# A change to a kernel

A Trainium2 kernel in raw Bass. Each change is traced through the code before it is run; then its result is given, and at the end why.

## The inputs

From the reference program:

~~~python
D_MODEL = 1024
BATCH = 1
SEQ = 1024
DEPTH = 1
DEC_BATCH = 8
DEC_SEQ = 4
PAST_LEN = 8192
PAGE_SIZE = 128
MIX_WIDTH = D_MODEL
POOL_WIDTH = MIX_WIDTH // 2
CONV_WIDTH = MIX_WIDTH - POOL_WIDTH
POOL_WINDOWS = (2, 4, 8, 16)
N_POOL_GROUPS = len(POOL_WINDOWS)
POOL_GROUP = POOL_WIDTH // N_POOL_GROUPS
POOL_STATE = max(POOL_WINDOWS) - 1
CONV_KERNEL = 31
CONV_STATE = CONV_KERNEL - 1
N_IN = POOL_WIDTH + 2 * CONV_WIDTH
PEER_HEADS = 8
PEER_KEY_DIM = 256
PEER_HALF = PEER_KEY_DIM // 2
N_KEYS = 128
N_EXPERTS = N_KEYS * N_KEYS
PEER_TOPK = 16
PEER_BLOCK = 128
N_MOD = 6
EPS = 1e-6
kernel_name = 'hybrid_pool_conformer_peer_adaln_step'
_drawn_inputs = setup_inputs
def setup_inputs(seed: int = 0) -> dict:
    key = jax.random.key(seed)
    ks = jax.random.split(key, 24)
    f32 = jnp.float32
    nrm = lambda k, shp, s: (jax.random.normal(k, shp, f32) * s).astype(f32)
    D = D_MODEL
    return {
        'x_prompt': nrm(ks[0], (BATCH, SEQ, D), 1.0),
        'x_sample': nrm(ks[1], (DEC_BATCH, DEC_SEQ, D), 1.0),
        'state_pool': nrm(ks[2], (DEPTH, DEC_BATCH, POOL_STATE, POOL_WIDTH), 1.0),
        'state_conv': nrm(ks[3], (DEPTH, DEC_BATCH, CONV_STATE, CONV_WIDTH), 0.5),
        'c_prompt': nrm(ks[4], (BATCH, D), 1.0),
        'c_sample': nrm(ks[5], (DEC_BATCH, D), 1.0),
        'w_ada': nrm(ks[6], (DEPTH, D, N_MOD * D), 0.5 * D ** -0.5),
        'b_ada': nrm(ks[7], (DEPTH, N_MOD * D), 0.02),
        'g_norm1': 1.0 + nrm(ks[8], (DEPTH, D), 0.05),
        'g_norm2': 1.0 + nrm(ks[9], (DEPTH, D), 0.05),
        'w_in': nrm(ks[10], (DEPTH, D, N_IN), D ** -0.5),
        'b_in': nrm(ks[11], (DEPTH, N_IN), 0.02),
        'w_pool': nrm(ks[12], (DEPTH, N_POOL_GROUPS, POOL_GROUP, POOL_GROUP), POOL_GROUP ** -0.5),
        'pool_scale': 1.0 + nrm(ks[13], (DEPTH, POOL_WIDTH), 0.1),
        'conv_w': nrm(ks[14], (DEPTH, CONV_KERNEL, 1, CONV_WIDTH), CONV_KERNEL ** -0.5),
        'conv_b': nrm(ks[15], (DEPTH, CONV_WIDTH), 0.02),
        'ln_g': 1.0 + nrm(ks[16], (DEPTH, CONV_WIDTH), 0.05),
        'ln_b': nrm(ks[17], (DEPTH, CONV_WIDTH), 0.02),
        'w_out': nrm(ks[18], (DEPTH, MIX_WIDTH, D), MIX_WIDTH ** -0.5),
        'b_out': nrm(ks[19], (DEPTH, D), 0.02),
        'w_query': nrm(ks[20], (DEPTH, D, PEER_HEADS * PEER_KEY_DIM), D ** -0.5),
        'sub_keys': nrm(ks[21], (DEPTH, PEER_HEADS, 2, N_KEYS, PEER_HALF), PEER_HALF ** -0.5),
        'u_table': nrm(ks[22], (DEPTH, N_EXPERTS, D), D ** -0.5),
        'v_table': nrm(ks[23], (DEPTH, N_EXPERTS, D), PEER_HEADS ** -0.5),
        'g_final': 1.0 + nrm(jax.random.fold_in(key, 99), (D,), 0.05),
    }
def setup_inputs(seed=0):
    import zlib
    import numpy as np
    out = dict(_drawn_inputs(seed))
    spreads = {}
    factors = {'g_norm2': 4.178,
     'b_in': 2.816,
     'pool_scale': 2.735,
     'conv_b': 8.0,
     'ln_g': 6.482,
     'ln_b': 21.447,
     'b_out': 6.887}
    for name, (base, spread) in spreads.items():
        noise = np.random.default_rng([zlib.crc32(name.encode()), seed]).standard_normal(out[name].shape)
        drawn = base * np.exp(spread * noise) if base else spread * noise
        out[name] = __import__('jax').numpy.asarray(drawn.astype(out[name].dtype))
    for name, factor in factors.items():
        out[name] = (out[name] * factor).astype(out[name].dtype)
    return out
~~~

## The kernel

This version passes the check below. Parts that the changes do not touch are left out, as marked.

~~~python
from contextlib import ExitStack
import concourse.bass as bass
from concourse import mybir
F32 = mybir.dt.float32
U32 = mybir.dt.uint32
ALU = mybir.AluOpType
ACT = mybir.ActivationFunctionType
AX = mybir.AxisListType.X
P = 128
D = 1024
KC = D // P
T = 1024
NB = T // P
NS = 8
TS = 4
S = NS * TS
# ... lines 17 to 20 left out
PS = 15
CK = 31
CS = CK - 1
GW = G * P
EPS = 1e-6
H = 8
K = 16
NKEY = 128
# ... lines 29 to 38 stand in the diff
LAST = NB - 1
SB = NB
GROUPS = [[0, 1], [2, 3, 4], [5, 6, 7, SB]]
# ... lines 42 to 48 stand in the diff
HK = KC // 2
def group_tiles(g):
    out = [("in", g, m, h) for m in range(3) for h in range(2)]
    out += [("out", g, n, i, h) for n in range(len(PASSES[g])) for i in range(2) for h in range(2)]
    return out + [("q", g, q, h) for q in range(PARTS) for h in range(2)]
# ... lines 54 to 64 left out
NTH = [sum(1 for j in range(i) if PLACE[j] == PLACE[i]) for i in range(len(TILES))]
# ... lines 66 to 68 left out
def rows(b):
    return P if b < NB else S
SCORES = [(0, 0), (1, 0), (2, 0), (0, 1), (1, 1), (2, 1), (3, 0), (3, 1)]
SCORES += [(part, b) for bs in GROUPS[1:] for part in range(PARTS) for b in bs]
SCORE_NO = {x: i for i, x in enumerate(SCORES)}
TOPS = [(part, b) for b in range(NB + 1) for part in range(PARTS)]
TOP_NO = {x: i for i, x in enumerate(TOPS)}
def query_steps(g):
    out = []
    for part in range(PARTS):
# ... lines 79 to 82 left out
        out.append(("s", part, bs[-1]))
# ... lines 84 to 86 left out
def top_steps(todo):
    out = []
    for i, x in enumerate(todo):
# ... lines 90 to 99 stand in the diff
    for i, b in enumerate(bs):
        out += [("xn", b)] + ([("gap", 2)] if i else []) + [("x", a) for a in bs[i - 1:i]]
    out += [("gap", 1), ("x", bs[-1])]
    out += [("gap", 2)] if SB in bs else []
# ... lines 104 to 106 left out
    out += [("mean", g), ("gap", 4 if g == 1 else 1), ("centre", g), ("gap", 1), ("square", g), ("gap", 1), ("var", g), ("gap", 1), ("silu", g), ("gap", 1)]
    for n, bl in enumerate(PASSES[g]):
        out += [("out", b, n, i, h) for i in range(2) for h in range(2) for b in bl]
        for b in bl:
            out += [("gap", 1 if b != SB else 3), ("add", b)]
        for b in bl:
            if b != SB:
                out += [("gap", 1), ("norm", b)]
        out += [("gap", 2)] + [("turn2", b) for b in bl if b != SB]
        if SB in bl:
            out += [("gap", 3), ("norm", SB), ("gap", 2), ("turn2", SB)]
# ... lines 118 to 120 left out
def lay_out():
    slots = [[] for _ in range((NB + 1) * NCH)]
    load = [0] * len(slots)
    scored = {}
    def cost(i):
        if i[0] in COST_BLOCK:
            return COST_BLOCK[i[0]] * sum(rows(b) for b in GROUPS[i[1]]) / P
        return COST.get(i[0], 0) / (2 if i[0] == "q" and i[2] == SB else 1)
    def fill(items, at, room):
        last = at
        for i in items:
            if i[0] == "gap":
                at = max(at, last + i[1])
# ... lines 134 to 140 stand in the diff
            last = at
            if i[0] == "s":
                scored["last"], scored[i[1:]] = at, at + 1
                for h in range(2):
                    slots[at + h].append(("best", *i[1:], h))
        return at
    def spread(items, s0, s1):
        n = sum(1 for i in items if i[0] == "top")
        at, last = float(s0), s0
        for i in items:
            if i[0] == "gap":
                at = max(at, last + i[1])
                continue
# ... lines 154 to 165 stand in the diff
            steps += [("state_out", s) for s in range(4)]
        at = fill(steps, at, ROOM[g])
    spread(top_steps([(part, 0) for part in range(1, PARTS)]), 0, 18)
    slots[5] += [("exp", 0, 0), ("nrm", 0, 0)]
    last = 0
    for b in range(1, NB + 1):
        last = spread(top_steps([(part, b) for part in range(PARTS)]), max(last, 24 + 30 * (b - 1)), min(24 + 30 * b, NB * NCH - 3))
    return slots
def build(nc, x_prompt, x_sample, state_pool, state_conv, c_prompt, c_sample, w_ada, b_ada, g_norm1, g_norm2,
# ... lines 175 to 178 left out
    mod_dram = nc.dram_tensor("mod_scratch", [12, P, P], F32, kind="Internal").ap()
    with ExitStack() as ctx:
        def sb(name, shape, dt=F32):
            return ctx.enter_context(nc.sbuf_tensor(name, shape, dt))
        def sem(name):
            return ctx.enter_context(nc.semaphore(name))
        ps = [ctx.enter_context(nc.psum_tensor(f"bank{i}", [P, HALF], F32)) for i in range(8)]
# ... lines 186 to 188 left out
        ident = sb("ident", [P, P])
# ... lines 190 to 216 left out
        BX = PS - 1
# ... lines 218 to 251 left out
        gate = sb("gate", [P, RING, H, K])
        eidf = sb("eidf", [P, 3, H * K])
        eid = sb("eid", [P, RING, H * K], U32)
        eids = sb("eids", [P, PK], U32)
        eidt = sb("eidt", [P, RING, P], U32)
        dot = sb("dot", [P, 2, H * K])
        act_w = sb("act_w", [P, H * K])
        actt = sb("actt", [P, P])
        XB, XW = 24, 280
        s_two = dring[:, :, :].rearrange("p (i a) k -> p i a k", i=2)
        act_x = sb("act_x", [P, 2, 4, XW])
# ... lines 263 to 300 left out
        c_in, par_in, wp_in, key_in, bada_in, g2_in, gfin_in = (
            sem(n) for n in ("c_in", "par_in", "wp_in", "key_in", "bada_in", "g2_in", "gfin_in"))
        w_at = [sem(f"w_at{i}") for i in range(len(places))]
        xr_in = [sem(f"xr_in{i}") for i in range(2)]
        bout0_in, gt1_in, mod2_in = (sem(n) for n in ("bout0_in", "gt1_in", "mod2_in"))
        bout_in, gt1s_in, mod2s_in, gt2_in, h2_in, y_in = (
            sem(n) for n in ("bout_in", "gt1s_in", "mod2s_in", "gt2_in", "h2_in", "y_in"))
        u_in = [sem(f"u_in{i}") for i in range(NU)]
        v_in = [sem(f"v_in{i}") for i in range(NV)]
        mod_stored = [sem(f"mod_stored{i}") for i in range(2)]
        mod_last = sem("mod_last")
        x1_stored = [sem(f"x1_stored{i}") for i in range(2)]
        h2_stored = [sem(f"h2_stored{i}") for i in range(2)]
        st_stored, y_stored = sem("st_stored"), sem("y_stored")
        const_ready, csil_ready, ct_ps, ct_ready, par_ps, par_ready, key_ps, key_ready, wp_ready = (
            sem(n) for n in ("const_ready", "csil_ready", "ct_ps", "ct_ready", "par_ps", "par_ready", "key_ps", "key_ready", "wp_ready"))
        mod_ps, mod_taken, modt_ps, modt_ready = (sem(n) for n in ("mod_ps", "mod_taken", "modt_ps", "modt_ready"))
        bada_zero, x_zero = sem("bada_zero"), sem("x_zero")
        xss, xstd, xn_ready, xt_ps, xt_taken, xs_ready = (
            sem(n) for n in ("xss", "xstd", "xn_ready", "xt_ps", "xt_taken", "xs_ready"))
        proj_ps, sig_ready, glu_done, hp_ready = (sem(n) for n in ("proj_ps", "sig_ready", "glu_done", "hp_ready"))
        diag_ready, diag_used, conv_taken, box_ready, pool_ps, pool_taken, head_ready = (
            sem(n) for n in ("diag_ready", "diag_used", "conv_taken", "box_ready", "pool_ps", "pool_taken", "head_ready"))
        mean_ps, xc_ready, sq_ready, var_ps, lnstd_ready, yn_ready, cm_ready = (
            sem(n) for n in ("mean_ps", "xc_ready", "sq_ready", "var_ps", "lnstd_ready", "yn_ready", "cm_ready"))
        zs_ps, zs_ready, new_ready, st_ps, st_ready = (sem(n) for n in ("zs_ps", "zs_ready", "new_ready", "st_ps", "st_ready"))
        mix_ps, x1_ready, ss_done, std_done, h2_ready, h2_ps, h2t_ready = (
# ... lines 328 to 340 stand in the diff
        def best(part, b):
            if b < 2:
                return sv[:, :, :], si[:, :, :]
            q = TOP_MEM[b]
            m = tops[:, part] if q == 4 else s_mem[:, q].rearrange("p a m -> p (a m)").rearrange("p (r v k) -> p r v k", r=PARTS, v=2)[:, part]
            return m[:, 0].rearrange("p (a k) -> p a k", a=4), m[:, 1].bitcast(U32).rearrange("p (a k) -> p a k", a=4)
        def norm_tile(b):
            return h2[:, b] if b < 2 else xr_at("x1", b)[0:rows(b)]
        def cols(b):
            i = GROUPS[GROUP_OF[b]].index(b)
            return i * P, rows(b)
        def h2_cols(b):
            return h2t[3] if b == SB else h2t[GROUPS[GROUP_OF[b]].index(b)]
        def pair(b):
            return PAIR[GROUPS[GROUP_OF[b]].index(b) % 2]
        def q_bank(b):
            return ps[2 + GROUPS[GROUP_OF[b]].index(b)]
# ... lines 358 to 373 left out
        XUSE = []
# ... lines 375 to 378 left out
        for s_, todo in enumerate(steps):
            for step in todo:
# ... lines 381 to 387 left out
                elif kind == "add":
                    transfers[s_ + 1].append(("x1", step[1]))
                    if step[1] == LAST:
                        transfers[s_ + 1].append(("gt1",))
                elif kind == "norm":
                    transfers[s_ + 2].append(("h2", step[1]))
                    if step[1] == LAST:
                        transfers[s_ + 2].append(("mod2",))
                elif kind == "turn2" and step[1] < LAST:
                    transfers[s_ + 1].append(("xr", XNO["x1", step[1]] + 2))
                elif kind == "state_out":
                    transfers[s_ + 1].append(("state", step[1]))
        transfers[12].append(("mod",))
# ... lines 401 to 406 left out
            h = t[-1] * HK * P
            return w[0, h:h + HK * P, n * HALF:(n + 1) * HALF].rearrange("(k p) n -> p k n", p=P)
# ... lines 409 to 415 stand in the diff
            k, m = (n - V_LAST) % (NV + NU), (n - V_LAST) // (NV + NU)
            if k < NV:
                return v_ring[:, k], v_in[k], V_LAST // NV + m
            return u_ring[:, k - NV], u_in[k - NV], U_ALL // NU + m
        def mod_row(eng, out, n, r, count, ready):
            src = mod_dram[2 * n:2 * n + 2].rearrange("n (j q) c -> q n j c", q=S)[r]
            eng.dma_start(out.rearrange("p (n j c) -> p n j c", n=2, j=4), src.unsqueeze(0).broadcast_to([count, 2, 4, P])).then_inc(ready, 16)
# ... lines 423 to 429 left out
        def _(sp):
# ... lines 431 to 434 left out
            def xr_load(i):
                use, b = XUSE[i]
                if i >= 2:
                    was, a = XUSE[i - 2]
# ... lines 439 to 454 left out
                else:
                    src = x_prompt[0, b * P:(b + 1) * P, :] if b < NB else x_sample.rearrange("b t d -> (b t) d")
                    sp.dma_start(xr[0:rows(b), i % 2], src).then_inc(xr_in[i % 2], 16)
# ... lines 458 to 460 left out
            def x1_store(b):
# ... lines 462 to 464 left out
                sp.dma_start(x1_dram[b * P:b * P + rows(b), :], xr_at("x1", b)[0:rows(b)]).then_inc(x1_stored[b % 2], 16)
            def h2_store(b):
# ... lines 467 to 469 left out
                sp.dma_start(h2_dram[b, 0:rows(b)], norm_tile(b)).then_inc(h2_stored[b % 2], 16)
# ... lines 471 to 476 left out
            def y_load(b):
                sp.wait_ge(x1_stored[b % 2], 16 * (b // 2 + 1))
                sp.dma_start(y[:, :], x1_dram[b * P:(b + 1) * P, :]).then_inc(y_in, 16)
            def y_store(b):
                sp.wait_ge(y_ready, b + 1)
                sp.dma_start(y_prompt[0, b * P:(b + 1) * P, :], y[:, :]).then_inc(y_stored, 16)
                sp.wait_ge(y_stored, (b + 1) * 16)
# ... lines 484 to 492 left out
            def state_store(s):
# ... lines 494 to 498 left out
                else:
                    for b in range(NS):
                        if s == 2:
                            sp.dma_start(pool_sample[0, b, PS - TS:PS, :], st_out[b * TS:(b + 1) * TS, 2]).then_inc(st_stored, 16)
                        else:
                            sp.dma_start(conv_sample[0, b, CS - TS:CS, :], st_out[b * TS:(b + 1) * TS, 3]).then_inc(st_stored, 16)
# ... lines 505 to 522 left out
            for row, n_rows, src in ((0, 12, b_in), (12, 4, conv_b), (16, 4, ln_g), (20, 4, ln_b), (24, 4, pool_scale), (28, 8, g_norm1)):
                sp.dma_start(prow[row:row + n_rows, :], src[0].rearrange("(c p) -> c p", p=P)).then_inc(par_in, 16)
# ... lines 525 to 547 left out
            sp.dma_start(pool_sample[0, :, 0:PS - TS, :], state_pool[0, :, TS:PS, :]).then_inc(st_stored, 16)
            sp.dma_start(conv_sample[0, :, 0:CS - TS, :], state_conv[0, :, TS:CS, :]).then_inc(st_stored, 16)
            for s, todo in enumerate(transfers):
                for t in todo:
# ... lines 552 to 564 left out
                        sample_mod2()
                    elif t[0] == "mod":
                        last_modulations()
# ... lines 568 to 576 stand in the diff
                sp.dma_start(y[j * S:j * S + NS, :], x1_dram[T:NT, :].rearrange("(r j) d -> j r d", j=TS)[j]).then_inc(y_in, 16)
                sp.dma_start(mod2[j * S:j * S + NS, GT2].rearrange("p (n j c) -> p n j c", n=2, j=4),
                             mod_dram[10:12].rearrange("n (j q) c -> q n j c", q=S)[1:NR]).then_inc(gt2_in, 16)
            sp.wait_ge(y_ready, NB + 1)
            for j in range(TS):
                sp.dma_start(y_sample[:, j, :], y[j * S:j * S + NS, :]).then_inc(y_stored, 16)
            sp.wait_ge(y_stored, NB * 16 + TS * 16)
            sp.wait_ge(st_stored, 16 * (4 + 2 * NS))
        @block.gpsimd
        def _(pool):
# ... lines 587 to 589 left out
            pool.memset(ident[:, :], 0.0)
            pool.drain()
            pool.affine_select(out=ident[:, :], in_=ident[:, :], compare_op=ALU.not_equal, fill=1.0, base=0,
# ... lines 593 to 637 left out
            def u_fetch(b, k):
                n = b * P + k
                if k % PK == 0:
                    if b < NB:
                        pool.wait_ge(found, TOP_NO[k // PK, b] + 1)
                    else:
                        pool.wait_ge(fold_ready, 1)
                if n >= NU:
                    pool.wait_ge(u_free, n - NU + 1)
                col = eid[:, b % RING, k:k + 1] if b < NB else eids[:, k:k + 1]
                pool.indirect_dma_start(u_ring[:, n % NU], None, u_table[0], bass.IndirectOffsetOnAxis(ap=col, axis=0)
# ... lines 649 to 658 stand in the diff
                    pool.wait_ge(v_free, n - NV - NU + 1)
# ... lines 660 to 666 stand in the diff
            for p in range(NB + 1):
                for c in range(NCH):
# ... lines 669 to 678 stand in the diff
            for i in range(S):
                v_fetch(NB, i)
        @block.scalar
        def _(act):
            act.wait_ge(c_in, 32)
            act.activation(csil, csil, ACT.Silu).then_inc(csil_ready, 1)
            def diagonals(g, c, q):
                if g == NG - 1 and c == 0 and q == 0:
                    act.wait_ge(s_used, PARTS * len(GROUPS[1]))
# ... lines 688 to 690 left out
                for j in range(4 * q, min(4 * q + 4, CK)):
                    last = act.activation(diag_at(g, c, j), ident[:, :], ACT.Copy, scale=cw[:, j, c:c + 1])
# ... lines 693 to 759 left out
            def query(part, b):
# ... lines 761 to 764 left out
                act.activation(qt[:, i % 2, :, 0:n], q_bank(b)[:, 0:4 * n].rearrange("p (a t) -> p a t", a=4), ACT.Copy).then_inc(qt_ready, 1)
            def take_scores(part, b):
                act.wait_ge(s_ps, SCORE_NO[part, b] + 1)
                if SCORE_NO[part, b] >= 2 * PARTS + 2:
                    act.wait_ge(s_used, SCORE_NO[part, b] - 2 * PARTS - 1)
                act.activation(s_at(part, b), ps[7][:, :].rearrange("p (a m) -> p a m", a=4), ACT.Copy).then_inc(s_taken, 1)
            def softmax(part, b):
                act.wait_ge(top_ready, TOP_NO[part, b] + 1)
                g = gate[:, b % RING, 2 * part:2 * part + 2, :]
                act.activation(g, g, ACT.Exp).then_inc(exp_ready, 1)
            def state_rows(s):
                act.wait_ge(st_ps, s + 1)
                n = (PS, CS, S, S)[s]
                act.activation(st_out[0:n, s], ps[2 + s % 2][0:n, :], ACT.Copy).then_inc(st_ready, 1)
            def gelu(b, part):
# ... lines 780 to 803 stand in the diff
            def next_tile(*used):
                i = tile_after(*used)
# ... lines 806 to 808 left out
            def keys(i):
                act.wait_ge(key_ps, i + 1)
                act.activation(keyt[:, 4 * i:4 * i + 4, :], ps[7 - i % 2][:, :].rearrange("p (a m) -> p a m", a=4), ACT.Copy).then_inc(key_ready, 1)
# ... lines 812 to 821 left out
            for m in (0, 2):
# ... lines 823 to 827 left out
                if m == 0:
# ... lines 829 to 835 left out
                    act.activation(wpn[:, :, :], wpn[:, :, :], ACT.Copy, scale=-1.0).then_inc(wp_ready, 1)
# ... lines 837 to 850 left out
            for part, b in SCORES[:2 * PARTS]:
                if (part, b) == (0, 1):
                    h2_root(1)
                    h2_columns(1)
                query(part, b)
# ... lines 856 to 867 stand in the diff
                        gelu(NB, 0)
                    for step in steps[p * NCH + c]:
# ... lines 870 to 909 left out
                            take_scores(*step[1:])
                        elif kind == "exp":
# ... lines 912 to 920 stand in the diff
            def modulation(n):
                dve.wait_ge(mod_ps, 2 * n + 2)
# ... lines 923 to 929 left out
                if n in (8, 9):
                    dve.drain()
                    last = dve.scalar_tensor_tensor(out=m, in0=m, scalar=1.0, in1=g2q[:, n - 8], op0=ALU.add, op1=ALU.mult)
                last.then_inc(mod_taken, 1)
            def norm_x(b):
                n = rows(b)
                x, s = xr_at("x", b)[0:n], sst[0:n, b % 2]
                xr_wait(dve, "x", b)
                dve.tensor_tensor_reduce(scratch[0:n, :], x, x, 1.0, 0.0, ALU.mult, ALU.add, s[:, 0:1]).then_inc(xss, 1)
# ... lines 939 to 941 left out
                dve.tensor_scalar(x, x, s[:, 2:3], None, ALU.mult).then_inc(xn_ready, 1)
# ... lines 943 to 949 left out
            def sample_columns():
                t0, n = cols(SB)
                dve.wait_ge(xt_taken, SB + 1)
# ... lines 953 to 977 left out
            def boxes(g):
                dve.wait_ge(hp_ready, g * G + G)
                todo = [(box_a, box_b, zp, BX + prompt_cols(g))]
# ... lines 981 to 1012 left out
            def scale(g):
# ... lines 1014 to 1018 left out
                dve.tensor_tensor(m, m, rs[:, 0:n].unsqueeze(1).broadcast_to([P, G, n]), ALU.mult).then_inc(yn_ready, 1)
            def add_x(b):
# ... lines 1021 to 1033 left out
                dve.tensor_tensor_reduce(scratch[0:n, :], x, x, 1.0, 0.0, ALU.mult, ALU.add, nst[0:n, b % 2, 0:1]).then_inc(ss_done, 1)
# ... lines 1035 to 1077 left out
            def key_numbers(a):
                shape = [P, 2, K, K]
                dve.tensor_tensor(hot[:, :, :, :], fhalff[:, :, a * K:(a + 1) * K].unsqueeze(3).broadcast_to(shape),
                                  iota[:, :].unsqueeze(1).unsqueeze(1).broadcast_to(shape), ALU.is_equal)
                dve.drain()
                dve.tensor_tensor(hot[:, :, :, :], hot[:, :, :, :], sif[:, a:4:2, :].unsqueeze(2).broadcast_to(shape), ALU.mult)
# ... lines 1084 to 1086 left out
            def piece(part, b, i):
                g = gate[:, b % RING, 2 * part:2 * part + 2, :]
                where = slice(part * PK, (part + 1) * PK)
# ... lines 1090 to 1092 left out
                elif i == 1:
                    key_top(part, b, 1)
                    key_top(part, b, 2)
# ... lines 1096 to 1101 stand in the diff
                    pair_top(part, b, 1)
                    dve.tensor_scalar(fhalf[:, :, 0:K], fpos[:, :, :], 4, None, ALU.logical_shift_right)
                    dve.tensor_scalar(fhalf[:, :, K:2 * K], fpos[:, :, :], K - 1, None, ALU.bitwise_and)
                    dve.drain()
                    dve.tensor_copy(fhalff[:, :, :], fhalf[:, :, :])
                elif i == 4:
                    dve.tensor_tensor(g, fv[:, :, :], fv[:, :, 0:1].broadcast_to([P, 2, K]), ALU.subtract)
                    dve.drain().then_inc(top_ready, 1)
                    key_numbers(0)
                else:
                    key_numbers(1)
                    e = eidf[:, b % 3, where]
                    dve.scalar_tensor_tensor(out=e.rearrange("p (a k) -> p a k", a=2),
                                             in0=keyno[:, 0], scalar=float(NKEY), in1=keyno[:, 1], op0=ALU.mult, op1=ALU.add)
                    dve.drain()
                    dve.tensor_copy(eid[:, b % RING, where], e)
                    dve.drain().then_inc(found, 1)
            def normalise(part, b):
                g = gate[:, b % RING, 2 * part:2 * part + 2, :]
                dve.wait_ge(exp_ready, TOP_NO[part, b] + 1)
                dve.tensor_reduce(fsum[:, 0:2], g, AX, ALU.add)
                dve.drain()
                dve.reciprocal(fsum[:, 0:2], fsum[:, 0:2])
# ... lines 1125 to 1134 stand in the diff
                    for c in range(G):
                        last = dve.tensor_copy(new_rows[:, a, c].rearrange("p (b t) -> p b t", b=NS), z[:, c, :, n:n + TS])
                last.then_inc(new_ready, 1)
            def chunk(b, c):
# ... lines 1139 to 1141 left out
                for j in range(CH):
                    k = c * CH + j
                    n = b * P + k
                    dve.wait_ge(u_in[n % NU], 16 * (n // NU + 1))
# ... lines 1146 to 1158 stand in the diff
                        part, where = slice(q * S, (q + 1) * S), slice(q * PK, (q + 1) * PK)
                        dve.tensor_tensor(act_w[part, where], dot[part, b % 2, 0:PK],
                                          gate[part, b % RING, 2 * q:2 * q + 2, :].rearrange("p h k -> p (h k)"), ALU.mult)
                dve.drain().then_inc(act_ready, 1)
            def finish(b):
                dve.wait_ge(v_free, P * (b + 1) if b < NB else P * NB + S)
                dve.wait_ge(gfin_in, 16)
                dve.wait_ge(gt2_in, 16 if b < NB else 16 * (1 + TS))
                for i in range(2):
                    dve.tensor_tensor(scratch[:, i * HALF:(i + 1) * HALF], acc[i][:, :], mod2[:, GT2, i * HALF:(i + 1) * HALF], ALU.mult)
                dve.drain().then_inc(acc_free, 1)
                dve.wait_ge(y_in, 16 * (b + 1 if b < NB else NB + TS))
                dve.tensor_tensor(y[:, :], y[:, :], scratch[:, :], ALU.add)
                dve.drain()
                dve.tensor_tensor_reduce(scratch[:, :], y[:, :], y[:, :], 1.0, 0.0, ALU.mult, ALU.add, st[:, 2:3]).then_inc(fin_ss, 1)
                dve.wait_ge(fin_std, b + 1)
                dve.reciprocal(st[:, 5:6], st[:, 3:4])
                dve.drain()
                dve.scalar_tensor_tensor(out=y[:, :], in0=y[:, :], scalar=st[:, 5:6], in1=gfin, op0=ALU.mult, op1=ALU.mult).then_inc(y_ready, 1)
                dve.drain()
# ... lines 1179 to 1194 left out
            dve.scalar_tensor_tensor(out=modt[:, 1], in0=m[:, KC:2 * KC, 0:NR], scalar=1.0, in1=g1t.unsqueeze(2).broadcast_to([P, KC, NR]),
                                     op0=ALU.add, op1=ALU.mult).then_inc(modt_ready, 1)
# ... lines 1197 to 1211 left out
            for p in range(NB + 1):
                for c in range(NCH):
# ... lines 1214 to 1216 left out
                    for step in steps[slot] if slot >= 0 else []:
# ... lines 1218 to 1241 left out
                        elif kind == "top":
                            piece(*step[1:])
# ... lines 1244 to 1265 stand in the diff
            def tile(*t):
                i = TILE_NO[t]
# ... lines 1268 to 1280 left out
            def modulation_turned(n):
                pe.wait_ge(mod_taken, n + 1)
                pe.transpose(ps[6][:, n * P:(n + 1) * P], modst[:, n % 2], ident[:, :]).then_inc(modt_ps, 1)
# ... lines 1284 to 1412 left out
            def scores(part, b):
# ... lines 1414 to 1419 left out
                for a in range(4):
                    if b < NB:
                        last = pe.matmul(ps[7][:, a * P:(a + 1) * P], qt[:, i % 2, a, :], keyt[:, part * 4 + a, :], start=True, stop=True)
                    else:
                        for j in range(4):
# ... lines 1425 to 1438 stand in the diff
                for c in range(G):
                    n = NS * PS
                    pe.transpose(ps[2][:, c * n:(c + 1) * n], sprow[:, c * P:(c + 1) * P], ident[0:n, 0:n])
                    for h in range(2):
                        last = pe.transpose(ps[3 + h][:, c * n:(c + 1) * n], scrow[:, h, c * P:(c + 1) * P], ident[0:n, 0:n])
                last.then_inc(zs_ps, 1)
            def states_out(s):
# ... lines 1446 to 1451 left out
                for c in range(G):
                    src = (zp[:, c, t:t + PS], zc[:, c, t:t + CS], new_rows[:, 0, c], new_rows[:, 1, c])[s]
# ... lines 1454 to 1466 stand in the diff
                i, r = c // 8, c % 8
                if r == 0:
                    pe.wait_ge(x_ready, 4 * b + i + 1)
# ... lines 1470 to 1476 stand in the diff
                        _, landed, times = v_place(n)
                        pe.wait_ge(landed, 16 * (times + 1))
                    for h in range(2):
                        for j in (j0, j0 + 1):
                            n = b * P + 4 * c + j
                            last = pe.matmul(acc[h][j * S:(j + 1) * S, :], act_x[:, i % 2, j, a:a + S],
                                             v_place(n)[0][:, h * HALF:(h + 1) * HALF], start=(c == 0), stop=(c == n_rows - 1))
                            if h:
                                last.then_inc(v_free, 1)
            pe.wait_ge(const_ready, 1)
            pe.wait_ge(csil_ready, 1)
            for k in range(KC):
                last = pe.transpose(ps[7][:, k * NR:(k + 1) * NR], csil[:, k * P:(k + 1) * P], ident[0:NR, 0:NR])
# ... lines 1490 to 1494 left out
            pe.transpose(ps[6][:, P:P + CK * G], cwrow, ident[0:CK * G, 0:CK * G]).then_inc(par_ps, 1)
# ... lines 1496 to 1526 left out
            for part, b in SCORES[:2 * PARTS]:
# ... lines 1528 to 1533 left out
                    for h in range(2):
                        mix(1, 0, 1, h)
            modulation(10)
# ... lines 1537 to 1546 stand in the diff
                            states_turned()
                        elif kind == "x":
                            x_turned(step[1])
# ... lines 1550 to 1562 left out
                            h2_turned(step[1])
                        elif kind == "q":
                            query(*step[1:])
# ... lines 1566 to 1575 stand in the diff
        'w_in', 'b_in', 'w_pool', 'pool_scale', 'conv_w', 'conv_b', 'ln_g', 'ln_b', 'w_out', 'b_out', 'w_query', 'sub_keys',
        'u_table', 'v_table', 'g_final']
_OUTS = [(1, T, D), (NS, TS, D), (1, 1, PS, GW), (1, 1, CS, GW), (1, NS, PS, GW), (1, NS, CS, GW)]
def kernel(**inputs):
# ... lines 1580 to 1585 left out
    for name in _INS:
        a = _np.ascontiguousarray(inputs[name])
        arrays[f"in_{name}_dram"] = a
        args.append(nc.dram_tensor(f"in_{name}_dram", a.shape, _mybir.dt.from_np(a.dtype), kind="ExternalInput").ap())
    for i, shape in enumerate(_OUTS):
        args.append(nc.dram_tensor(f"out_{i}_dram", shape, _mybir.dt.float32, kind="ExternalOutput").ap())
# ... lines 1592 to 1594 left out
~~~

## The check

Each version is built for the chip and then run in the instruction-level simulator with its race detector on. The run must end, and the outputs must be finite and agree with the reference within bounds. A version can fail by a data race, a semaphore race, a deadlock, NaN or inf, wrong values, a read of memory that it has not written, or a refusal by the build. The simulator fills memory that was never written with NaN and refuses most reads of bytes that still belong to an earlier tile.

## Change 1, to the kernel above

~~~diff
--- before.py
+++ after.py
@@ -29,10 +29,12 @@
 HALF = 512
 CH = 4
 NCH = P // CH
+LAG = NCH // 2
 NSG = S // 4
 PARTS = 4
 PK = H * K // PARTS
 PIECES = 6
+HK2 = H * K // 2
 NU = 6
 NV = 6
 RING = 3
@@ -42,7 +44,7 @@
 NG = len(GROUPS)
 GROUP_OF = {b: g for g, bs in enumerate(GROUPS) for b in bs}
 PASSES = [[bs[i:i + 2] for i in range(0, len(bs), 2)] for bs in GROUPS]
-ROOM = [None, 4.8, 4.6]
+ROOM = [None, 6.6, 6.4]
 MAXP = 3 * P
 MAXN = MAXP + S
 W_IN, W_OUT, W_Q = (2, 1, 0), (0, 1), (0, 1, 2, 3)
@@ -90,10 +92,10 @@
         was = todo[i - 1:i]
         out += [("top", *x, j) for j in range(first_piece(x[1]), 1)] + [("exp", *w) for w in was]
         out += [("top", *x, j) for j in range(max(1, first_piece(x[1])), 3)] + [("nrm", *w) for w in was]
-        last = [w[1] for w in was if w[0] == PARTS - 1]
-        out += [("turn", b) for b in last] + [("top", *x, i) for i in range(3, PIECES)] + [("turned", b) for b in last]
+        half = [(w[1], w[0] // 2) for w in was if w[0] % 2 and w != (1, SB)]
+        out += [("turn", *h) for h in half] + [("top", *x, 3)] + [("turned", *h) for h in half] + [("top", *x, 4), ("top", *x, 5)]
     b = todo[-1][1]
-    return out + [("gap", 1), ("exp", *todo[-1]), ("turn", b), ("gap", 1), ("nrm", *todo[-1]), ("gap", 1), ("turned", b)]
+    return out + [("gap", 1), ("exp", *todo[-1]), ("turn", b, 1), ("gap", 1), ("nrm", *todo[-1]), ("gap", 1), ("turned", b, 1)]
 def mixer_steps(g):
     bs = GROUPS[g]
     out = [("state",), ("gap", 1)] if SB in bs else []
@@ -134,7 +136,8 @@
                 continue
             if i[0] == "s":
                 at = max(at, scored.get("last", 0) + 2)
-            while load[at] >= (room if at >= NCH else 8):
+            while load[at] >= (room if at >= LAG else 8):
+                load[at + 1] += load[at] - (room if at >= LAG else 8)
                 at += 1
             slots[at].append(i)
             load[at] += cost(i)
@@ -154,12 +157,14 @@
             if i[0] == "top" and i[3] == first_piece(i[2]) and i[1:3] in scored:
                 at = max(at, scored[i[1:3]] + 1)
             last = int(at)
+            if i[0] == "turn" and last % LAG > LAG - 5:
+                last = at = last // LAG * LAG + LAG
             slots[last].append(i)
             if i[0] == "top":
                 at += max(s1 - at, 1) / n
                 n -= 1
         return last
-    at = 5
+    at = 2
     for g in range(1, NG):
         steps = mixer_steps(g) + [("gap", 1)] + query_steps(g)
         if SB in GROUPS[g]:
@@ -328,13 +333,18 @@
             sem(n) for n in ("mix_ps", "x1_ready", "ss_done", "std_done", "h2_ready", "h2_ps", "h2t_ready"))
         out_used, q_used, q_ps, qt_ready, s_ps, s_taken, s_used, top_ready, exp_ready, found = (
             sem(n) for n in ("out_used", "q_used", "q_ps", "qt_ready", "s_ps", "s_taken", "s_used", "top_ready", "exp_ready", "found"))
-        eidt_ps, eidt_ready, fold_ready = sem("eidt_ps"), sem("eidt_ready"), sem("fold_ready")
+        eidt_ps, eidt_ready, fold_ready, s0_used = sem("eidt_ps"), sem("eidt_ready"), sem("fold_ready"), sem("s0_used")
         u_free, v_free, gel_ready, act_ready, act_ps, act_taken, x_ready, acc_free, fin_ss, fin_std, y_ready = (
             sem(n) for n in ("u_free", "v_free", "gel_ready", "act_ready", "act_ps", "act_taken", "x_ready", "acc_free", "fin_ss", "fin_std", "y_ready"))
         steps = lay_out()
         DVE_LAG = 1
-        SPREAD_AT = (0, 1, 10, 18)
-        turned = [sum(1 for s_ in range((p + 1) * NCH) for step in steps[s_] if step[0] == "turn") for p in range(NB + 1)]
+        SPREAD_AT = (0, 1)
+        turned = [sum(1 for s_ in range(LAG * (i + 1)) for step in steps[s_] if step[0] == "turn") for i in range(2 * NB)]
+        turned.append(2 * NB + 1)
+        def halves(s):
+            return min(s // LAG, 2 * NB)
+        def v_chunk(s):
+            return divmod(s - LAG, NCH) if 0 <= s - LAG < NB * NCH else None
         def s_at(part, b):
             return s_two[:, SCORE_NO[part, b] % 2] if b > 1 else s_mem[:, part] if b else s0[:, part]
         TOP_MEM = {2: 4, 3: 0, 4: 1, 5: 2, 6: 3, 7: 4, SB: 0}
@@ -409,7 +419,7 @@
         def tile_after(*t):
             i = TILE_NO[t]
             return next((j for j in range(i + 1, len(TILES)) if PLACE[j] == PLACE[i]), None)
-        V_LAST, U_ALL = LAST * P + CH * (NSG + 2), NB * P + NSG * CH
+        V_LAST, U_ALL = LAST * P + CH * (LAG + NSG + 1), NB * P + NSG * CH
         def v_place(n):
             if n < V_LAST:
                 return v_ring[:, n % NV], v_in[n % NV], n // NV
@@ -568,9 +578,9 @@
                 p = s // NCH
                 if s % NCH == NCH - 2 and 0 < p < NB:
                     h2_load(p + 1)
-                if s % NCH == 3 and p >= 2:
-                    y_store(p - 2)
-                    y_load(p - 1)
+                if s % NCH == LAG + 3 and 0 < p < NB:
+                    y_store(p - 1)
+                    y_load(p)
             y_store(LAST)
             sp.wait_ge(x1_stored[SB % 2], 16 * (SB // 2 + 1))
             for j in range(TS):
@@ -649,10 +659,13 @@
                                         ).then_inc(u_in[n % NU], 16)
             def v_fetch(b, i):
                 n = b * P + i
-                if i == 0:
-                    pool.wait_ge(eidt_ready, b + 1)
+                h, pair_no = divmod(i, HK2)
+                if pair_no == 0:
+                    pool.wait_ge(eidt_ready, 2 * b + h + 1)
                 if n == 0:
                     pool.wait_ge(mod_ps, 2 * 12)
+                if n == 4:
+                    pool.wait_ge(s0_used, 1)
                 if V_LAST + NV <= n < V_LAST + NV + NU:
                     pool.wait_ge(u_free, n - V_LAST - NV + 1 + U_ALL - NU)
                 elif n >= V_LAST + NV + NU:
@@ -660,7 +673,7 @@
                 elif n >= NV:
                     pool.wait_ge(v_free, n - NV + 1)
                 place, landed, _ = v_place(n)
-                t = S * (i % 4) + i // 4 if b < NB else i
+                t = HK2 * h + 16 * (pair_no % 4) + pair_no // 4 if b < NB else i
                 pool.indirect_dma_start(place, None, v_table[0],
                                         bass.IndirectOffsetOnAxis(ap=eidt[:, b % RING, t:t + 1], axis=0)
                                         ).then_inc(landed, 16)
@@ -669,10 +682,11 @@
                     for j in range(CH):
                         if p < NB or c < NSG:
                             u_fetch(p, c * CH + j)
-                    for j in range(CH):
-                        if p:
-                            v_fetch(p - 1, c * CH + j)
-                    if p == 0 and c == NCH // 2:
+                    if v_chunk(p * NCH + c):
+                        b, vc = v_chunk(p * NCH + c)
+                        for j in range(CH):
+                            v_fetch(b, vc * CH + j)
+                    if p == 0 and c == LAG - 3:
                         pool.wait_ge(mod_taken, 12)
                         pool.memset(act_x[:, :, :, :], 0.0)
                         pool.drain().then_inc(x_zero, 1)
@@ -780,24 +794,27 @@
                 act.wait_ge(u_free, b * P + (part + 1) * PK)
                 g = dot[:, b % 2, part * PK:(part + 1) * PK]
                 act.activation(g, g, ACT.Gelu).then_inc(gel_ready, 1)
-            def take_weights(b):
-                act.wait_ge(act_ps, b + 1)
-                if b:
-                    act.wait_ge(x_ready, 4 * b)
+            def take_weights(b, h):
+                i = 2 * b + h
+                act.wait_ge(act_ps, i + 1)
+                if i:
+                    act.wait_ge(x_ready, 2 * i)
                 act.activation(actt[:, :], ps[6][:, P:2 * P], ACT.Copy).then_inc(act_taken, 1)
             def spread(b, i):
-                act.wait_ge(act_taken, b + 1)
+                act.wait_ge(act_taken, 2 * b + i // 2 + 1)
                 if b == 0 and i == 0:
                     act.wait_ge(x_zero, 1)
                 n = b * P + S * i
                 if n >= 2 * S:
                     act.wait_ge(v_free, n - S)
+                spots = act_x[:, i % 2, :, XB:XB + 8 * S].rearrange("p j (r c) -> p j r c", c=S)
                 if b < NB:
-                    src = actt[:, :].rearrange("p (j r) -> p j r", j=4)[:, :, 8 * i:8 * i + 8]
+                    src = actt[:, :].rearrange("p (j a q) -> p j a q", j=4, a=2)[:, :, :, 8 * (i % 2):8 * (i % 2) + 8]
+                    act.activation(spots[0:HK2, :, :, 0], src[0:HK2, :, 0], ACT.Copy)
+                    act.activation(spots[HK2:P, :, :, 16], src[HK2:P, :, 1], ACT.Copy).then_inc(x_ready, 1)
                 else:
-                    src = actt[:, 0:S].rearrange("p (r j) -> p j r", j=TS)
-                spots = act_x[:, i % 2, :, XB:XB + 8 * S].rearrange("p j (r c) -> p j r c", c=S)[:, :, :, 0]
-                act.activation(spots, src, ACT.Copy).then_inc(x_ready, 1)
+                    act.activation(spots[HK2:P, :, :, 16], spots[HK2:P, :, :, 17], ACT.Copy)
+                    act.activation(spots[:, :, :, 0], actt[:, 0:S].rearrange("p (r j) -> p j r", j=TS), ACT.Copy).then_inc(x_ready, 1)
             def fin_root(b):
                 act.wait_ge(fin_ss, b + 1)
                 act.activation(st[:, 3:4], st[:, 2:3], ACT.Sqrt, bias=eps_c[:, :], scale=1.0 / D).then_inc(fin_std, 1)
@@ -856,12 +873,18 @@
                 take_scores(part, b)
             for p in range(NB + 1):
                 for c in range(NCH):
-                    if p and c == 0:
-                        take_weights(p - 1)
-                    if p and c in SPREAD_AT:
-                        spread(p - 1, SPREAD_AT.index(c))
-                    if c == 0 and p > 1:
-                        fin_root(p - 2)
+                    if v_chunk(p * NCH + c):
+                        b, vc = v_chunk(p * NCH + c)
+                        h, i = divmod(vc, LAG)
+                        if i == 0:
+                            take_weights(b, h)
+                        if i in SPREAD_AT:
+                            spread(b, 2 * h + SPREAD_AT.index(i))
+                    if p == NB and c == NSG + 2:
+                        take_weights(NB, 0)
+                        spread(NB, 0)
+                    if c == LAG and p:
+                        fin_root(p - 1)
                     if p < NB and c % 8 == 7:
                         gelu(p, c // 8)
                     if p == NB and c == NSG - 1:
@@ -912,9 +935,6 @@
                             softmax(*step[1:])
                         elif kind == "state_out":
                             state_rows(step[1])
-            take_weights(NB)
-            spread(NB, 0)
-            fin_root(LAST)
             fin_root(NB)
         @block.vector
         def _(dve):
@@ -1096,6 +1116,8 @@
                 elif i == 2:
                     if b < 2:
                         key_top(part, b, 3)
+                    if (part, b) == (PARTS - 1, 0):
+                        dve.drain().then_inc(s0_used, 1)
                     dve.tensor_copy(sif[:, :, :], best(part, b)[1])
                     pair_top(part, b, 0)
                 elif i == 3:
@@ -1125,10 +1147,16 @@
                 dve.drain()
                 dve.tensor_tensor(g, g, fsum[:, 0:2].unsqueeze(2).broadcast_to([P, 2, K]), ALU.mult)
                 dve.drain()
-            def transposed_numbers(b):
-                dve.wait_ge(eidt_ps, b + 1)
-                n = rows(b)
-                dve.tensor_copy(eidt[:, b % RING, 0:n], ps[6][:, 0:n]).then_inc(eidt_ready, 1)
+            def transposed_numbers(b, h):
+                if b < NB:
+                    dve.wait_ge(eidt_ps, 2 * b + h + 1)
+                    to = eidt[:, b % RING, h * HK2:(h + 1) * HK2].rearrange("p (j q) -> p j q", j=4)
+                    src = ps[6][:, 0:P].rearrange("p (j a q) -> p j a q", j=4, a=2)
+                    dve.tensor_copy(to[0:HK2], src[0:HK2, :, 0])
+                    dve.tensor_copy(to[HK2:P], src[HK2:P, :, 1]).then_inc(eidt_ready, 1)
+                else:
+                    dve.wait_ge(eidt_ps, 2 * NB + 1)
+                    dve.tensor_copy(eidt[:, b % RING, 0:S], ps[6][:, 0:S]).then_inc(eidt_ready, 1)
             def new_states():
                 dve.wait_ge(q_ps, len(SCORES))
                 for a, (z, n) in enumerate(((zps, PS), (zcs, CS))):
@@ -1146,13 +1174,17 @@
                     dve.tensor_tensor_reduce(u_ring[:, n % NU], u_ring[:, n % NU], h2[:, b % 2], 1.0, 0.0, ALU.mult, ALU.add,
                                              dot[:, b % 2, k:k + 1]).then_inc(u_free, 1)
                 dve.drain()
-            def weigh(b):
+            def weigh(b, h):
                 if b < NB:
-                    dve.wait_ge(gel_ready, PARTS * (b + 1))
-                    dve.tensor_tensor(act_w[:, :], dot[:, b % 2], gate[:, b % RING].rearrange("p h k -> p (h k)"), ALU.mult)
+                    dve.wait_ge(gel_ready, PARTS * b + 2 * h + 2)
+                    if b:
+                        dve.wait_ge(act_ps, 2 * b + h - 1)
+                    where = slice(h * HK2, (h + 1) * HK2)
+                    dve.tensor_tensor(act_w[:, where], dot[:, b % 2, where],
+                                      gate[:, b % RING, h * H // 2:(h + 1) * H // 2].rearrange("p h k -> p (h k)"), ALU.mult)
                 else:
                     dve.wait_ge(gel_ready, PARTS * NB + 1)
-                    dve.wait_ge(act_ps, NB)
+                    dve.wait_ge(act_ps, 2 * NB)
                     dve.memset(act_w[:, :], 0.0)
                     dve.drain()
                     for q in range(4):
@@ -1244,22 +1276,23 @@
                         elif kind == "nrm":
                             normalise(*step[1:])
                         elif kind == "turned":
-                            transposed_numbers(step[1])
+                            transposed_numbers(*step[1:])
                         elif kind == "state_out" and step[1] == 0:
                             new_states()
                     if p == 0 and c in (8, 9):
                         modulation(2 + c)
                     if p and c == 0:
-                        weigh(p - 1)
-                    if p > 1 and c == 0:
-                        finish(p - 2)
+                        weigh(p - 1, 1)
+                    if p < NB and c == LAG:
+                        weigh(p, 0)
+                    if p and c == LAG:
+                        finish(p - 1)
                     if p == NB and c == NSG:
-                        weigh(NB)
+                        weigh(NB, 0)
                     if p == LAST and c == NCH - 1:
                         for q in range(4):
                             dve.tensor_copy(eids[q * S:(q + 1) * S, :], eid[q * S:(q + 1) * S, SB % RING, q * PK:(q + 1) * PK])
                         dve.drain().then_inc(fold_ready, 1)
-            finish(LAST)
             finish(NB)
         @block.tensor
         def _(pe):
@@ -1425,14 +1458,18 @@
                             last = pe.matmul(ps[7][j * S:(j + 1) * S, a * P:(a + 1) * P], qt[:, i % 2, a, 0:S], keyt[:, part * 4 + a, :],
                                              start=True, stop=True)
                 last.then_inc(s_ps, 1)
-            def numbers(b, p):
-                pe.wait_ge(found, TOP_NO[PARTS - 1, b] + 1)
-                if b:
-                    pe.wait_ge(eidt_ready, b)
-                if p:
-                    pe.wait_ge(act_taken, p)
-                n = rows(b)
-                pe.transpose(ps[6][:, 0:n], eidf[0:n, b % 3, :], ident[0:n, 0:n]).then_inc(eidt_ps, 1)
+            def numbers(b, h, s):
+                pe.wait_ge(found, TOP_NO[2 * h + 1, b] + 1)
+                if b + h:
+                    pe.wait_ge(eidt_ready, 2 * b + h if b < NB else 2 * b)
+                if halves(s):
+                    pe.wait_ge(act_taken, halves(s))
+                if b < NB:
+                    for a in range(2):
+                        last = pe.matmul(ps[6][a * HK2:(a + 1) * HK2, 0:P], eidf[:, b % 3, h * HK2:(h + 1) * HK2], ident[:, :], start=True, stop=True)
+                else:
+                    last = pe.transpose(ps[6][:, 0:S], eidf[0:S, b % 3, :], ident[0:S, 0:S])
+                last.then_inc(eidt_ps, 1)
             def states_turned():
                 xr_wait(pe, "state", 0)
                 xr_wait(pe, "state", 1)
@@ -1454,13 +1491,16 @@
                     n = (PS, CS, S, S)[s]
                     last = pe.transpose(ps[2 + s % 2][0:n, c * P:(c + 1) * P], src, ident[:, :])
                 last.then_inc(st_ps, 1)
-            def weights(b):
-                pe.wait_ge(act_ready, b + 1)
-                pe.wait_ge(eidt_ready, turned[min(b, LAST)])
-                if b:
-                    pe.wait_ge(act_taken, b)
+            def weights(b, h):
+                i = 2 * b + h
+                pe.wait_ge(act_ready, i + 1)
+                pe.wait_ge(eidt_ready, turned[i])
+                if i:
+                    pe.wait_ge(act_taken, i)
                 if b < NB:
-                    pe.transpose(ps[6][:, P:2 * P], act_w[:, :], ident[:, :]).then_inc(act_ps, 1)
+                    for a in range(2):
+                        last = pe.matmul(ps[6][a * HK2:(a + 1) * HK2, P:2 * P], act_w[:, h * HK2:(h + 1) * HK2], ident[:, :], start=True, stop=True)
+                    last.then_inc(act_ps, 1)
                 else:
                     pe.matmul(ps[6][:, P:P + S], act_w[:, :], sel[:, :], start=True, stop=True).then_inc(act_ps, 1)
             def tokens(b, c):
@@ -1470,7 +1510,7 @@
                 if c == 0 and b:
                     pe.wait_ge(acc_free, b)
                 n_rows = NCH if b < NB else NSG
-                a = XB + 31 * r - 8 * i
+                a = XB + 31 * r - 8 * (i % 2)
                 for j0 in (0, 2):
                     for j in (j0, j0 + 1):
                         n = b * P + 4 * c + j
@@ -1537,10 +1577,13 @@
             modulation(11)
             for p in range(NB + 1):
                 for c in range(NCH):
-                    if p:
-                        if c == 0:
-                            weights(p - 1)
-                        tokens(p - 1, c)
+                    if v_chunk(p * NCH + c):
+                        b, vc = v_chunk(p * NCH + c)
+                        if vc % LAG == 0:
+                            weights(b, vc // LAG)
+                        tokens(b, vc)
+                    if p == NB and c == NSG + 2:
+                        weights(NB, 0)
                     for step in steps[p * NCH + c]:
                         kind = step[0]
                         if kind == "state":
@@ -1566,10 +1609,9 @@
                         elif kind == "s":
                             scores(*step[1:])
                         elif kind == "turn":
-                            numbers(step[1], p)
+                            numbers(*step[1:], p * NCH + c)
                         elif kind == "state_out":
                             states_out(step[1])
-            weights(NB)
             for c in range(NSG):
                 tokens(NB, c)
 _INS = ['x_prompt', 'x_sample', 'state_pool', 'state_conv', 'c_prompt', 'c_sample', 'w_ada', 'b_ada', 'g_norm1', 'g_norm2',
~~~

### Trace

1. Hunks, in diff order.
- Constants: `LAG`=16 and `HK2`=64 are new, `ROOM` is raised.
- `top_steps`: one `turn`/`turned` per half block, and none for `(SB, 0)`.
- `fill` carries excess load forward and starts at slot 2. `spread` moves late turns to the next multiple of 16.
- `s0_used`, `halves` and `v_chunk` are new; `SPREAD_AT` and `turned` change.
- `V_LAST` changes, and the y store/load moves to slot 32p+19.
- `v_fetch` gets a new column order and two waits; the `act_x` zeroing moves to c=13.
- ACT: `take_weights` and `spread` work per half, and `fin_root` moves to c=16.
- DVE: `s0_used` increment, half `transposed_numbers`, half `weigh`, `finish` at c=16.
- PE: half `numbers` and `weights` as two matmuls each into `ps[6]`, `tokens` offset `8 * (i % 2)`, and new loop positions.

2. Do the numbers and weights meet the right token? `numbers` puts experts 64h..64h+63 on partitions 0..63 and again on 64..127, with 128 token columns. The copy keeps a=0 for the lower partitions and a=1 for the upper. Column `HK2*h+16*j+q` of `eidt` is therefore token 32j+q below and 32j+16+q above. `v_fetch` uses j=`pair_no % 4` and q=`pair_no // 4`, so q = vc % 16. `spread` takes q = 8(i%2)+r from the same a. All agree.

3. Does the window select one column per half? It starts at 24+31r-8(i%2). The lower spot 24+32r lands at r+8(i%2), in 0..15, and the upper spot 16 later, in 16..31. Neighbour r-1 lies at most at 15-32=-17 (lower) or 15-16=-1 (upper), and neighbour r+1 at 32 or more. The last window ends at 24+217+32=273, under 280. Each token meets h=0 in chunks 0..15 and h=1 in 16..31. `start=(c == 0)` covers all 32 rows of each quadrant.

4. Sample block: old upper spots at offset 16 would pollute. `spread(NB, 0)` copies offset 17 onto 16. Offset 17 was last written by the memset, so it is zero. Offset 0 is then written on all partitions. `actt[:, 0:S]` as (r j) matches t=i in `v_fetch`.

5. Operands: the matmuls have K=128, M=64, output partitions 0 or 64, N=128 fp32 in one bank. The copies start at partition 0 or 64 on both sides. Shapes are [64,4,16] for `eidt` and [64,4,8] for `act_x`. Expert numbers below 16384 times 1.0 are exact. The PSUM page of the Trainium skill says `first_mm` clears bits, not data, so the other column range of `ps[6]` survives.

6. `ps[6]` sharing. `weights` i runs at slot 16(i+1), before that slot's steps, so weights issued by slot s number s//16, which is `halves(s)`. Slot 256 gives 16. `numbers` waits for that `act_taken` and the preceding `eidt_ready`; `weights` waits for `turned[i]` and `act_taken` i. ACT and DVE reads of the bank are thus never concurrent with each other or with PE. Turns total 16+1=17, the appended value.

7. `act_w`: `weigh` i waits `act_ps` i-1, so weights i-2, the last reader of the same half, has finished. The first two need nothing. The sample one waits 16, which is all of them. `actt`: `take_weights` waits `x_ready` 2i, two spreads per half; for NB that is 32. `act_x`: `v_free` n-S covers the previous use of buffer i%2. For NB, 992 covers chunks 16..23 of block 7.

8. Are turns in time, and can one straddle a boundary and stall the pool? Block 0: tops at slots 0..17, turn 9, turned 10; the second turn 18, turned 20. Block 1: step 1.25, turn at 42 (42%16=10), turned 44, DVE at 45, before `v_fetch(1, 0)` at 48. Its second is at 53, turned 55.
For b≥2 `first_piece` is left out. Taking 2, which the `if b < 2` in piece 2 suggests, block 4's second turn moves 143→144. Block 5's moves 173→176. Block 6's is at 203, turned 205, before 208. Block 7's first moves 221→224 and is needed at 240. SB's moves 252→256, turned 258, before weights at 266. Half 0 of block b is normalised near 30b+13, before its `weigh` at 32b+16. This depends on the scores being early enough; the costs are left out, but room has risen and the start is earlier.

9. Cycle at slot 32p+16? DVE runs `weigh(p,0)`, which needs gelu at 32p+15, and then `finish(p-1)`, which needs `tokens(p-1,31)` on PE at 32p+15. PE `weights` needs `act_ready`, given before `finish`; `tokens(p,0)` waits `acc_free` p, given inside `finish`. ACT spreads wait for `act_taken` and old `v_free`, then `fin_root(p-1)` supplies `fin_std`. The pool has issued slot 16's u rows first. No cycle closes.

10. SP: at 32p+19 it stores y(p-1) after `y_ready` p, then loads y(p), for p=1..7; the tail stores 7. `finish(0)` at slot 48 needs `y_load(0)`, whose call is left out. The printed `y_load` itself waits only for block 0's x1, and nothing printed places the call late.

11. Early V rows: n=0 waits `mod_ps` 24; n=4 waits `s0_used`. Piece (3,0,2) is at slot 14, DVE 15, and `key_top(...,3)` is the last printed `s0` use; n=4 is fetched at 17. The aliasing declaration is left out; four parts of 512 floats are two 4 KiB V rows, which fits ring slots 4 and 5.

12. `act_x` zeroing at c=13 waits `mod_taken` 12, reached at DVE c=9. Accumulator banks at slot 16 come after those modulations through `act_ready` and `x_ready`.

13. Tail: `V_LAST`=896+4·25=996=6·166, and `U_ALL`=1056=6·176, so ring counts stay whole. n=1002 is fetched in slot 266, after the last u fetch at 263, and waits `u_free` 1051. `v_fetch(NB, 0)` waits `eidt_ready` 17.

14. Rings: `eidt` of b is rewritten near 30b+14, after `finish(b-3)` at 32b-16; for b=7 that is 225 against 208. `gate` part 0 of b is written near 30b-6, after `weigh(b-3,1)` at 32b-64.

15. Weighing: the riskiest new access is the V fetch into memory that still held block 0's scores, closed by `pool.wait_ge(s0_used, 1)`. The bank-6 sharing closes through `halves(s)` and `turned[i]`. Residual risk lies in the unseen aliases, slot costs and `y_load(0)`. No printed line leads to a failure, so a pass is forecast.

Verdict before the run: it passes the check (chance of passing: 77 in 100).

### Result

The version passed the check. It also gave the right result on a Trainium2 chip.

## Why change 1 passed

A near version deadlocked:

~~~text
DeadlockException: Deadlock detected!
simulate(): machine quiescent with 13 timeline(s) still parked — deadlock:
  Core 0: PE waits for DVE, DVE waits for PL, PL waits for PE.
  Core 0: PE is stuck at I-22737 (EventSemaphore, just before kernel.py:1500): eidt_ready (Sem212) is 14 and must be >= 15. DVE I-16022 (TensorCopy, kernel.py:1154) would add 1, but comes 10 instructions after I-16012, where DVE is stuck; 2 more instructions would add to it.
[cut]
~~~

From that version to this one:

~~~diff
--- before.py
+++ after.py
@@ -94,5 +94,5 @@
         out += [("top", *x, j) for j in range(max(1, first_piece(x[1])), 3)] + [("nrm", *w) for w in was]
         half = [(w[1], w[0] // 2) for w in was if w[0] % 2 and w != (1, SB)]
-        out += [("turn", *h) for h in half] + [("top", *x, 3), ("top", *x, 4)] + [("turned", *h) for h in half] + [("top", *x, 5)]
+        out += [("turn", *h) for h in half] + [("top", *x, 3)] + [("turned", *h) for h in half] + [("top", *x, 4), ("top", *x, 5)]
     b = todo[-1][1]
     return out + [("gap", 1), ("exp", *todo[-1]), ("turn", b, 1), ("gap", 1), ("nrm", *todo[-1]), ("gap", 1), ("turned", b, 1)]
@@ -158,4 +158,6 @@
                 at = max(at, scored[i[1:3]] + 1)
             last = int(at)
+            if i[0] == "turn" and last % LAG > LAG - 5:
+                last = at = last // LAG * LAG + LAG
             slots[last].append(i)
             if i[0] == "top":
~~~

The fragile place is a half-block boundary. `weights(b, h)` waits `pe.wait_ge(eidt_ready, turned[i])`, and `turned` counts every `turn` laid in a slot below `LAG * (i + 1)`. If such a turn's copy sits well past the boundary, PE cannot start the tokens. No new `v_free` comes, Pool stops at a V row before it fetches later U rows, and DVE waits for those rows ahead of the copy.

That is the message's cycle: PE at `eidt_ready` 14 of 15, DVE 10 instructions before the missing TensorCopy, Pool waiting for PE. The fifteenth turn is `(7, 0)`. By the printed arithmetic the stuck wait is likely that of `weights(6, 1)` at slot 224. The near layout puts the turn at 221 or 222 (`first_piece` is left out), and the copy, behind `top` 3 and 4, at 225, one slot later on DVE.

Now `last % LAG > LAG - 5` moves the turn of `(6, 1)` from 204 to 208, which makes block 7 start at 210. The turn of `(7, 0)` then falls at 223 or 224, and the same rule puts a 223 at 224, so `weights(6, 1)` waits only for 14. Putting `turned` before `top` 4 shortens the distance for the turns of half 0 that stay. Other unmoved turns end before their boundary. The deciding rule, that a counted copy must be reachable without the tokens its wait holds back, comes from the code and the message.

The trace in hindsight. The forecast was right. Step 8 decided it, asking about straddling and moving block 7's turn to 224, but it never ran the PE, DVE, Pool cycle.

False in step 8: `spread` ends at s1, so "at 53, turned 55" is 54 and 56; "143→144" is 144, unmoved; "203, turned 205, before 208" is a turn computed at 204, moved to 208 and turned at 210, which still precedes its fetches at 224; "221→224" therefore starts at 223 with `first_piece` 2; "252→256" starts at 253; and "173→176" is 180, unmoved, since the scores of block 5 delay its tops. False in step 14: "32b-16" is 32b-48, so "208" is 176.

Step 8 guessed `first_piece` 2; with it and no score delay, the near layout would likely stop earlier. Steps 10 and 11 rested on left-out lines. The pass settles the `y_load(0)` and alias doubts for this run.

To carry over. When a wait threshold is counted from schedule slots, check for each producer near a boundary that its completing copy is reachable on its engine without the work which that wait holds back.
